# A change to a kernel

A Trainium2 kernel in Tile for eight cores. Each change is traced through the code before it is run; then its result is given, and at the end why.

## The inputs

From the reference program:

~~~python
D_MODEL = 1024
BATCH = 1
SEQ = 2048
DEPTH = 1
D_MIX = D_MODEL
D_POOL = D_MIX // 2
POOL_WINDOWS = (2, 4, 8, 16)
N_POOL_GROUPS = len(POOL_WINDOWS)
POOL_GROUP = D_POOL // N_POOL_GROUPS
D_CONV = D_MIX - D_POOL
CONV_WIDTH = 3
D_PROJ = D_POOL + 3 * D_CONV
N_EXPERTS = 16
N_EXPERT_GROUPS = 4
EXPERTS_PER_GROUP = N_EXPERTS // N_EXPERT_GROUPS
TOP_K = 2
D_EXPERT = D_MODEL // 2
EXPERT_BLOCK = 128
ALPHA = float((2 * DEPTH) ** 0.25)
BETA = float((8 * DEPTH) ** -0.25)
LN_EPS = 1e-5
kernel_name = "hybrid_pool_conv_grouped_moe_deepnorm"
_drawn_inputs = setup_float32
def setup_float32(seed: int = 0) -> dict:
    key = jax.random.key(0)
    ks = jax.random.split(key, 20)
    f32 = jnp.float32
    nrm = lambda k, shape: jax.random.normal(k, shape, f32)
    return {
        "x": nrm(ks[0], (BATCH, SEQ, D_MODEL)),
        "ln_in_g": 1.0 + 0.02 * nrm(ks[1], (D_MODEL,)),
        "ln_in_b": 0.02 * nrm(ks[2], (D_MODEL,)),
        "w_in": nrm(ks[3], (DEPTH, D_MODEL, D_PROJ)) * D_MODEL ** -0.5,
        "pool_w": nrm(ks[4], (DEPTH, N_POOL_GROUPS, POOL_GROUP, POOL_GROUP)) * POOL_GROUP ** -0.5,
        "pool_scale": 1.0 + 0.1 * nrm(ks[5], (DEPTH, D_POOL)),
        "conv_w": nrm(ks[6], (DEPTH, CONV_WIDTH, D_CONV)) * CONV_WIDTH ** -0.5,
        "conv_b": 0.02 * nrm(ks[7], (DEPTH, D_CONV)),
        "w_out": nrm(ks[8], (DEPTH, D_MIX, D_MODEL)) * (D_MIX ** -0.5 * BETA),
        "ln1_g": 1.0 + 0.02 * nrm(ks[9], (DEPTH, D_MODEL)),
        "ln1_b": 0.02 * nrm(ks[10], (DEPTH, D_MODEL)),
        "w_router": nrm(ks[11], (D_MODEL, N_EXPERTS)) * D_MODEL ** -0.5,
        "router_bias": 0.01 * nrm(ks[12], (N_EXPERTS,)),
        "exp_w1": nrm(ks[13], (DEPTH, N_EXPERTS, D_MODEL, D_EXPERT)) * D_MODEL ** -0.5,
        "exp_w3": nrm(ks[14], (DEPTH, N_EXPERTS, D_MODEL, D_EXPERT)) * D_MODEL ** -0.5,
        "exp_w2": nrm(ks[15], (DEPTH, N_EXPERTS, D_EXPERT, D_MODEL)) * (D_EXPERT ** -0.5 * BETA),
        "ln2_g": 1.0 + 0.02 * nrm(ks[16], (DEPTH, D_MODEL)),
        "ln2_b": 0.02 * nrm(ks[17], (DEPTH, D_MODEL)),
    }
def setup_float32(seed=0):
    import zlib
    import numpy as np
    out = dict(_drawn_inputs(seed))
    spreads = {}
    factors = {}
    for name, (base, spread) in spreads.items():
        noise = np.random.default_rng([zlib.crc32(name.encode()), seed]).standard_normal(out[name].shape)
        drawn = base * np.exp(spread * noise) if base else spread * noise
        out[name] = __import__('jax').numpy.asarray(drawn.astype(out[name].dtype))
    for name, factor in factors.items():
        out[name] = (out[name] * factor).astype(out[name].dtype)
    return out
def setup_inputs():
    return {k: jnp.asarray(v).astype(jnp.bfloat16) for k, v in setup_float32(0).items()}
~~~

## The kernel

This version passes the check below.

~~~python
import contextlib
import numpy as np
import concourse.bass as bass
from concourse import mybir
from concourse.replica_groups import get_cc_xor_peer_info
BF = mybir.dt.bfloat16
F32 = mybir.dt.float32
I32 = mybir.dt.int32
ALU = mybir.AluOpType
ACT = mybir.ActivationFunctionType
AX = mybir.AxisListType
G8 = [list(range(8))]
P = 128
D = 1024
T = 256
H = 16
TH = T + H
C = 48
NB = C // 16
SW = 8 * C + 2
NE = 16
ALPHA = float(2 ** 0.25)
EPS = 1e-5
WINS = (2, 4, 8, 16)
RSQRT_MAGIC = 1597463007.0
def input_shard_spec():
    return {}
def core_table():
    tab = np.zeros((8, P, 65), np.float32)
    for c in range(8):
        tab[c, :, 64] = 0.0 if c == 0 else 1.0
        for g, w in enumerate(WINS):
            for i in range(16):
                n = min(i + 1, w) if c == 0 else w
                tab[c, :, g * 16 + i] = 1.0 / n
    return tab
def const_tables():
    ident = np.eye(P, dtype=np.float32)
    su = np.triu(np.ones((P, P), np.float32), 1)
    ones = np.ones((P, P), np.float32)
    iota1 = np.tile(np.arange(1, C + 1, dtype=np.float32), (P, 1))
    tri = np.zeros((4, 4), np.float32)
    for e in range(4):
        for o in range(4):
            tri[e, o] = 1.0 if o < e else 0.0
    tri = np.tile(tri.reshape(1, 16), (P, 1))
    gk = np.tile(np.array([4, 3, 2, 1], np.float32), (P, 1))
    bits = np.array([ALPHA], np.float32).view(np.uint32)
    hi = float((bits & np.uint32(0xFFFF0000)).view(np.float32)[0])
    return np.concatenate([ident, su, ones, iota1, tri, gk, ident * hi, ident * (ALPHA - hi)], axis=1).astype(np.float32)
def kernel(tc, ins, outs):
    nc = tc.nc
    V = nc.vector
    out = outs[0]
    NCON = 5 * P + C + 20
    ctab = nc.inline_tensor(core_table(), name="core_tab")
    ktab = nc.inline_tensor(const_tables(), name="const_tab")
    with contextlib.ExitStack() as st:
        pw = st.enter_context(tc.sbuf_pool(name="wts", bufs=1))
        pc = st.enter_context(tc.sbuf_pool(name="consts", bufs=1))
        pa = st.enter_context(tc.sbuf_pool(name="acts", bufs=1))
        sb3 = st.enter_context(tc.sbuf_pool(name="stage", bufs=3))
        wk = st.enter_context(tc.sbuf_pool(name="work", bufs=2))
        pp = st.enter_context(tc.psum_pool(name="ps", bufs=2))
        x = ins["x"]
        xb = pa.tile([P, 6, D], BF, name="xb", tag="xb")
        xt = xb[:, 0:2]
        xn = xb[:, 2:4]
        xh = xb[:H, 4]
        xnh = xb[:H, 5]
        vec0 = pc.tile([16, P], BF, name="vec0")
        nc.sync.dma_start(out=vec0[0:8, :], in_=ins["ln_in_g"][:].rearrange("(k p) -> k p", p=P))
        nc.sync.dma_start(out=vec0[8:16, :], in_=ins["ln_in_b"][:].rearrange("(k p) -> k p", p=P))
        pid = nc.sync.partition_id()
        con = pc.tile([P, NCON], BF, name="con")
        nc.gpsimd.dma_start(out=con[:], in_=ktab[:, :])
        vecs = pc.tile([36, P], BF, name="vecs")
        row = 0
        for nm, n in (("ln1_g", 8), ("ln1_b", 8), ("pool_scale", 4), ("conv_w", 12), ("conv_b", 4)):
            a = ins[nm]
            if nm == "conv_w":
                src = a[0].rearrange("w (k p) -> (w k) p", p=P)
            else:
                src = a[0].rearrange("(k p) -> k p", p=P)
            nc.gpsimd.dma_start(out=vecs[row:row + n, :], in_=src)
            row += n
        ident = con[:, 0:P]
        su = con[:, P:2 * P]
        ones = con[:, 2 * P:3 * P]
        iota1 = con[:, 3 * P:3 * P + C]
        tri = con[:, 3 * P + C:3 * P + C + 16]
        gk = con[:, 3 * P + C + 16:3 * P + C + 20]
        alpha_hi = con[:, 3 * P + C + 20:4 * P + C + 20]
        alpha_lo = con[:, 4 * P + C + 20:5 * P + C + 20]
        idf = pc.tile([P, P], F32, name="idf")
        nc.sync.dma_start(out=xh, in_=x[0, bass.ds(((pid + 7) % 8) * T + (T - H), H), :])
        nc.sync.dma_start(out=xt[:, 0, :], in_=x[0, bass.ds(pid * T, P), :])
        nc.sync.dma_start(out=xt[:, 1, :], in_=x[0, bass.ds(pid * T + P, P), :])
        tab = pc.tile([P, 65], F32, name="tab")
        nc.sync.dma_start(out=tab[:], in_=ctab[bass.ds(pid, 1), :, :].rearrange("o p f -> p (o f)"))
        win = pw.tile([P, 8, 2048], BF, name="win", tag="big")
        wsrc = ins["w_in"][0].rearrange("(k p) f -> p k f", p=P)
        poolw = pc.tile([P, 4, P], BF, name="poolw")
        for lo in (0, 1536, 1024, 512):
            nc.sync.dma_start(out=win[:, :, lo:lo + 512], in_=wsrc[:, :, lo:lo + 512])
            if lo == 0:
                nc.sync.dma_start(out=poolw[:], in_=ins["pool_w"][0].rearrange("g c d -> c g d"))
        bc = {}
        def load_bc(nm):
            t_ = pc.tile([P, D], BF, name="bc_" + nm, tag="bc", bufs=3)
            a = ins[nm]
            a = a[:] if nm.startswith("ln_in") else a[0]
            nc.sync.dma_start(out=t_[:], in_=a.partition_broadcast(P))
            bc[nm] = t_
        load_bc("ln_in_g")
        load_bc("ln_in_b")
        wout = pw.tile([P, 8, D], BF, name="wout", tag="wout")
        for lo in (0, 512):
            nc.sync.dma_start(out=wout[:, :, lo:lo + 512], in_=ins["w_out"][0].rearrange("(k p) f -> p k f", p=P)[:, :, lo:lo + 512])
        wr = pc.tile([P, 8, NE], BF, name="wr")
        nc.sync.dma_start(out=wr[:], in_=ins["w_router"].rearrange("(k p) e -> p k e", p=P))
        rb = pc.tile([P, NE], BF, name="rb")
        nc.sync.dma_start(out=rb[:], in_=ins["router_bias"][:].partition_broadcast(P))
        w1 = [pw.tile([P, 8, 512], BF, name=f"w1_{j}") for j in range(2)]
        w3 = [pw.tile([P, 8, 512], BF, name=f"w3_{j}") for j in range(2)]
        w2 = [pw.tile([P, 4, D], BF, name=f"w2_{j}") for j in range(2)]
        load_bc("ln1_g")
        for j in range(2):
            if j == 1:
                load_bc("ln1_b")
            e = pid * 2 + j
            nc.sync.dma_start(out=w1[j][:], in_=ins["exp_w1"][0, bass.ds(e, 1)].rearrange("o (k p) f -> p (o k) f", p=P))
            nc.sync.dma_start(out=w3[j][:], in_=ins["exp_w3"][0, bass.ds(e, 1)].rearrange("o (k p) f -> p (o k) f", p=P))
            nc.sync.dma_start(out=w2[j][:], in_=ins["exp_w2"][0, bass.ds(e, 1)].rearrange("o (k p) f -> p (o k) f", p=P))
        load_bc("ln2_g")
        load_bc("ln2_b")
        one1 = pc.tile([1, P], F32, name="one1")
        V.memset(one1[:], 1.0)
        warm = pc.tile([1, 2], F32, name="warm")
        nc.scalar.activation(warm[:, 0:1], one1[:, 0:1], ACT.Exp)
        V.tensor_copy(idf[:], ident)
        R = [pp.tile([P, 512], F32, name=f"R{i}", tag=f"R{i}", bufs=1) for i in range(4)]
        Q = [pp.tile([P, 512], F32, name=f"Q{i}", tag=f"Q{i}", bufs=1) for i in range(2)]
        cnt = {"R": 0, "Q": 0}
        def nextR(ring=4, base=0):
            key = "R%d%d" % (ring, base)
            cnt[key] = cnt.get(key, 0) + 1
            return R[base + (cnt[key] - 1) % ring]
        def nextQ():
            cnt["Q"] += 1
            return Q[(cnt["Q"] - 1) % 2]
        def rsqrt(rs, var):
            v = wk.tile([P, 1], F32, name="rv")
            y = wk.tile([P, 1], F32, name="ry")
            a = wk.tile([P, 1], F32, name="ra")
            V.tensor_scalar(v[:], var, EPS, 256.0, ALU.add, ALU.mult)
            V.tensor_scalar(y[:].bitcast(I32), v[:].bitcast(I32), -0.5, RSQRT_MAGIC, ALU.mult, ALU.add)
            V.scalar_tensor_tensor(a[:], y[:], v[:], y[:], ALU.mult, ALU.mult)
            V.scalar_tensor_tensor(y[:], a[:], -3.0, y[:], ALU.add, ALU.mult)
            V.scalar_tensor_tensor(a[:], y[:], v[:], y[:], ALU.mult, ALU.mult)
            V.scalar_tensor_tensor(rs, a[:], -12.0, y[:], ALU.add, ALU.mult)
        v0T = pc.tile([P, 16], F32, name="v0T")
        vT = pc.tile([P, 36], F32, name="vT")
        hT = pa.tile([P, 8, TH], BF, name="hT")
        hres = [sb3.tile([P, D], F32, name=f"hres{t}", tag="st") for t in range(2)]
        mvi = pc.tile([P, 3, 2], F32, name="mvi")
        rsi = pc.tile([P, 3], F32, name="rsi")
        nmi = pc.tile([P, 3], F32, name="nmi")
        V.memset(mvi[:], 1.0)
        tv0 = pp.tile([P, 16], BF, name="tv0", tag="sm", bufs=2)
        nc.tensor.transpose(tv0[:], vec0[:, :], con[:16, 0:16])
        V.tensor_copy(v0T[:], tv0[:])
        def warm_pe(bank, n):
            for i in range(n):
                nc.tensor.matmul(bank[:, 0:384], ident, con[:, 0:384], start=True, stop=True)
        warm_pe(R[3], 18)
        def stats_in(i):
            if i == 1:
                nc.scalar.activation(xnh, xh, ACT.Identity, scale=-1.0 / (32 * D), accum_out=mvi[:H, 1, 0:1])
                nc.scalar.activation(xnh, xh, ACT.Square, scale=1.0 / 32, bias=mvi[:H, 1, 0:1], accum_out=mvi[:H, 1, 1:2])
            else:
                src = xt[:, i // 2, :]
                s6 = wk.tile([P, 2, 6], F32, name="s6")
                for q in range(2):
                    V.bn_stats(s6[:, q, :], src[:, q * 512:(q + 1) * 512])
                V.bn_aggr(mvi[:, i, :], s6[:])
            rsqrt(rsi[:, i:i + 1], mvi[:, i, 1:2])
            V.scalar_tensor_tensor(nmi[:, i:i + 1], mvi[:, i, 0:1], 32.0 if i == 1 else -1.0, rsi[:, i:i + 1], ALU.mult, ALU.mult)
        def norm_in(i):
            src, dst, p, lo = ((xt[:, 0, :], xn[:, 0, :], P, H), (xh, xnh, H, 0), (xt[:, 1, :], xn[:, 1, :], P, H + P))[i]
            if i != 1:
                V.tensor_scalar(dst[:, 0:512], src[:, 0:512], mvi[:p, i, 0:1], rsi[:p, i:i + 1], ALU.subtract, ALU.mult)
            lo_ = 0 if i == 1 else 512
            nc.scalar.activation(dst[:, lo_:D], src[:, lo_:D], ACT.Identity, scale=rsi[:p, i:i + 1], bias=nmi[:p, i:i + 1])
            tp = pp.tile([P, 8, P], BF, name="tp", tag="sm", bufs=2)
            for k in range(8):
                nc.tensor.transpose(tp[:, k, 0:p], dst[:, k * P:(k + 1) * P], con[:p, 0:p])
            if i == 1:
                th_ = wk.tile([P, 8, H], F32, name="th_", bufs=1)
                V.tensor_tensor(th_[:], tp[:, :, 0:H], v0T[:, 0:8].unsqueeze(2).to_broadcast([P, 8, H]), ALU.mult)
                V.tensor_tensor(th_[:], th_[:], v0T[:, 8:16].unsqueeze(2).to_broadcast([P, 8, H]), ALU.add)
                V.tensor_scalar(hT[:, :, 0:H], th_[:], tab[:, 64:65], None, ALU.mult)
                return
            for k in range(8):
                o_ = hT[:, k, lo:lo + p]
                if k % 2 == 0:
                    V.tensor_scalar(o_, tp[:, k, 0:p], v0T[:, k:k + 1], v0T[:, 8 + k:9 + k], ALU.mult, ALU.add)
                else:
                    nc.scalar.activation(o_, tp[:, k, 0:p], ACT.Identity, scale=v0T[:, k:k + 1], bias=v0T[:, 8 + k:9 + k])
        def residual_in(t):
            i = 2 * t
            nc.gpsimd.tensor_scalar(hres[t][:], xt[:, t, :], mvi[:, i, 0:1], rsi[:, i:i + 1], ALU.subtract, ALU.mult)
            nc.gpsimd.tensor_tensor(hres[t][:], hres[t][:], bc["ln_in_g"][:], ALU.mult)
            nc.gpsimd.tensor_tensor(hres[t][:], hres[t][:], bc["ln_in_b"][:], ALU.add)
        stats_in(1)
        stats_in(0)
        norm_in(0)
        norm_in(1)
        stats_in(2)
        norm_in(2)
        tv = pp.tile([P, 36], BF, name="tv", tag="sm", bufs=2)
        nc.tensor.transpose(tv[:], vecs[:, :], con[:36, 0:36])
        V.tensor_copy(vT[:], tv[:])
        vS = [pa.tile([P, TH], F32, name=f"vS{g}") for g in range(4)]
        zS = [pa.tile([P, TH], F32, name=f"zS{g}") for g in range(4)]
        catT = [pa.tile([P, 8, P], BF, name=f"catT{t}") for t in range(2)]
        def span(t):
            return (0, H + P) if t == 0 else (H + P, TH)
        def proj(ct, lo, hi):
            ps = nextR(2, 0 if lo < P else 2)
            for k in range(8):
                nc.tensor.matmul(ps[:, 0:hi - lo], win[:, k, ct * P:(ct + 1) * P], hT[:, k, lo:hi], start=(k == 0), stop=(k == 7))
            return ps
        pls = {}
        def pool_group(t, g):
            lo, hi = span(t)
            ps = proj(g, lo, hi)
            nc.scalar.copy(vS[g][:, lo:hi], ps[:, 0:hi - lo])
            b0 = t * P
            v = vS[g][:, b0:b0 + H + P]
            cur = v
            W = H + P
            for l in range(g + 1):
                sh = 1 << l
                lo_ = 2 * sh - 1
                nx = wk.tile([P, W], F32, name=f"s{l % 2}")
                V.tensor_tensor(nx[:, lo_:W], cur[:, lo_:W], cur[:, lo_ - sh:W - sh], ALU.add)
                cur = nx
            pl = wk.tile([P, P], BF, name="pl", bufs=7)
            V.scalar_tensor_tensor(pl[:], cur[:, H:W], 1.0 / WINS[g], v[:, H:W], ALU.mult, ALU.subtract)
            if t == 0:
                tm = wk.tile([P, H], F32, name="tm")
                V.tensor_tensor(tm[:], cur[:, H:2 * H], tab[:, g * 16:(g + 1) * 16], ALU.mult)
                V.tensor_tensor(pl[:, 0:H], tm[:], v[:, H:2 * H], ALU.subtract)
            pls[t, g] = pl
        def pool_mix(t, g):
            mx = nextR(2, 2 * t)
            nc.tensor.matmul(mx[:, 0:P], poolw[:, g, :], pls[t, g][:], start=True, stop=True)
            nc.scalar.activation(catT[t][:, g, :], mx[:, 0:P], ACT.Identity, scale=vT[:, 16 + g:17 + g])
        def conv_u(t, j):
            lo, hi = span(t)
            pu = proj(12 + j, lo, hi)
            nc.scalar.copy(zS[j][:, lo:hi], pu[:, 0:hi - lo])
        def conv_z(t, j):
            lo, hi = span(t)
            pz = proj(8 + j, lo, hi)
            V.tensor_tensor(zS[j][:, lo:hi], zS[j][:, lo:hi], pz[:, 0:hi - lo], ALU.mult)
        def conv_out(t, j):
            c0 = H + t * P
            z = zS[j]
            y = wk.tile([P, P], F32, name="y")
            nc.scalar.activation(y[:], z[:, c0:c0 + P], ACT.Identity, scale=vT[:, 28 + j:29 + j], bias=vT[:, 32 + j:33 + j])
            V.scalar_tensor_tensor(y[:], z[:, c0 - 1:c0 + P - 1], vT[:, 24 + j:25 + j], y[:], ALU.mult, ALU.add)
            V.scalar_tensor_tensor(y[:], z[:, c0 - 2:c0 + P - 2], vT[:, 20 + j:21 + j], y[:], ALU.mult, ALU.add)
            pb = proj(4 + j, c0, c0 + P)
            V.tensor_tensor(catT[t][:, 4 + j, :], y[:], pb[:, 0:P], ALU.mult)
        def each(f, t):
            for j in range(4):
                f(t, j)
        g32 = pc.tile([P, 8, NE], F32, name="g32")
        nc.gpsimd.tensor_tensor(g32[:], wr[:], vT[:, 0:8].unsqueeze(2).to_broadcast([P, 8, NE]), ALU.mult)
        b1b = pc.tile([P, 8], BF, name="b1b")
        nc.gpsimd.tensor_copy(b1b[:], vT[:, 8:16])
        bwr = pc.tile([1, NE], F32, name="bwr")
        def router_bias():
            pbw = pp.tile([P, NE], F32, name="pbw", tag="sm", bufs=2)
            for k in range(8):
                nc.tensor.matmul(pbw[0:1, :], b1b[:, k:k + 1], wr[:, k, :], start=(k == 0), stop=(k == 7))
            V.tensor_copy(bwr[:], pbw[0:1, :])
        x1 = [pa.tile([P, D], BF, name=f"x1_{t}") for t in range(2)]
        h1 = x1
        gate = [pa.tile([P, NE], F32, name=f"gate{t}") for t in range(2)]
        PA = [[pa.tile([P, 8, C], BF, name=f"PA{t}{j}") for j in range(2)] for t in range(2)]
        CT = [[pa.tile([P, NB, P], BF, name=f"CT{t}{j}") for j in range(2)] for t in range(2)]
        RX = [[None, None], [None, None]]
        rr = [None, None]
        def ln_tail(halves):
            s6 = wk.tile([P, 2, 6], F32, name="s6")
            for hf in range(2):
                V.bn_stats(s6[:, hf, :], halves[hf])
            mv = wk.tile([P, 2], F32, name="mv")
            V.bn_aggr(mv[:], s6[:])
            rs = wk.tile([P, 1], F32, name="rs")
            rsqrt(rs[:], mv[:, 1:2])
            nm = wk.tile([P, 1], F32, name="nm")
            V.scalar_tensor_tensor(nm[:], mv[:, 0:1], -1.0, rs[:], ALU.mult, ALU.mult)
            return mv, rs, nm
        def out_proj(t):
            pms = []
            for hf in range(2):
                pm = nextQ()
                for k in range(8):
                    nc.tensor.matmul(pm[:], catT[t][:, k, :], wout[:, k, hf * 512:(hf + 1) * 512], start=(k == 0), stop=(k == 7))
                pms.append(pm)
            return pms
        def ln_1(t, pms):
            r = rr[t] = hres[t]
            for hf in range(2):
                sl = slice(hf * 512, (hf + 1) * 512)
                V.scalar_tensor_tensor(r[:, sl], hres[t][:, sl], ALPHA, pms[hf][:], ALU.mult, ALU.add)
            mv, rs, nm = ln_tail([r[:, 0:512], r[:, 512:D]])
            V.tensor_scalar(r[:, 0:512], r[:, 0:512], mv[:, 0:1], rs[:, :], ALU.subtract, ALU.mult)
            nc.scalar.activation(r[:, 512:D], r[:, 512:D], ACT.Identity, scale=rs[:, :], bias=nm[:, :])
            nc.gpsimd.tensor_tensor(h1[t][:], r[:], bc["ln1_g"][:], ALU.mult)
            nc.gpsimd.tensor_tensor(h1[t][:], h1[t][:], bc["ln1_b"][:], ALU.add)
        RS = [None, None]
        SX = {}
        def route_logits(t):
            x1T = wk.tile([P, 8, P], F32, name="x1T", tag="xo", bufs=1)
            for q in range(2):
                tx = pp.tile([P, 4, P], F32, name="tx", tag="sm", bufs=2)
                for k in range(4):
                    nc.tensor.transpose(tx[:, k, :], rr[t][:, (4 * q + k) * P:(4 * q + k + 1) * P], idf[:])
                if q == 0:
                    V.tensor_copy(x1T[:, 0:4], tx[:])
                else:
                    nc.scalar.copy(x1T[:, 4:8], tx[:])
            plg = pp.tile([P, NE], F32, name="plg", tag="sm", bufs=2)
            for k in range(8):
                nc.tensor.matmul(plg[:], x1T[:, k, :], g32[:, k, :], start=(k == 0), stop=False)
            nc.tensor.matmul(plg[:], one1[:, :], bwr[:, :], start=False, stop=True)
            rt = lambda shape, nm, dt=F32: wk.tile(shape, dt, name=nm, bufs=1)
            mx = rt([P, 1], "mx")
            V.tensor_reduce(mx[:], plg[:], AX.X, ALU.max, negate=True)
            ex = rt([P, NE], "ex")
            sm = rt([P, 1], "smx")
            nc.scalar.activation(ex[:], plg[:], ACT.Exp, bias=mx[:], accum_out=sm[:])
            V.reciprocal(sm[:], sm[:])
            pr = rt([P, NE], "pr")
            V.tensor_scalar(pr[:], ex[:], sm[:], None, ALU.mult)
            sel = rt([P, NE], "sel")
            V.tensor_tensor(sel[:], pr[:], rb[:], ALU.add)
            s4 = sel[:].rearrange("p (g e) -> p g e", e=4)
            pairs = rt([P, 4, 6], "pairs")
            V.tensor_tensor(pairs[:, :, 0:3], s4[:, :, 0:3], s4[:, :, 1:4], ALU.add)
            V.tensor_tensor(pairs[:, :, 3:5], s4[:, :, 0:2], s4[:, :, 2:4], ALU.add)
            V.tensor_tensor(pairs[:, :, 5:6], s4[:, :, 0:1], s4[:, :, 3:4], ALU.add)
            gs = rt([P, 4], "gs")
            V.tensor_reduce(gs[:], pairs[:], AX.X, ALU.max)
            oth = s4.unsqueeze(2).to_broadcast([P, 4, 4, 4])
            own = s4.unsqueeze(3).to_broadcast([P, 4, 4, 4])
            cmp = rt([P, 4, 4, 4], "cmp")
            V.tensor_tensor(cmp[:], oth, own, ALU.is_gt)
            ceq = rt([P, 4, 4, 4], "ceq")
            V.tensor_tensor(ceq[:], oth, own, ALU.is_equal)
            gm = rt([P, 1], "gm")
            V.tensor_reduce(gm[:], gs[:], AX.X, ALU.max)
            ceqf = ceq[:].rearrange("p g e o -> p g (e o)")
            V.tensor_tensor(ceqf, ceqf, tri.unsqueeze(1).to_broadcast([P, 4, 16]), ALU.mult)
            V.scalar_tensor_tensor(gs[:], gs[:], gm[:], gk, ALU.is_equal, ALU.mult)
            V.tensor_tensor(cmp[:], cmp[:], ceq[:], ALU.add)
            gm2 = rt([P, 1], "gm2")
            V.tensor_reduce(gm2[:], gs[:], AX.X, ALU.max)
            nb = rt([P, 4, 4], "nb")
            V.tensor_reduce(nb[:], cmp[:], AX.X, ALU.add)
            V.tensor_scalar(gs[:], gs[:], gm2[:], None, ALU.is_equal)
            mg = rt([P, 4, 4], "mg")
            V.tensor_scalar(mg[:], nb[:], 2.0, None, ALU.is_lt)
            M = rt([P, NE], "M", BF)
            V.tensor_tensor(M[:].rearrange("p (g e) -> p g e", e=4), mg[:], gs[:].unsqueeze(2).to_broadcast([P, 4, 4]), ALU.mult)
            RS[t] = pr, M
        def route_rank(t):
            pr, M = RS[t]
            rt = lambda shape, nm, dt=F32: wk.tile(shape, dt, name=nm, bufs=1)
            prk = pp.tile([P, 2, NE], F32, name="prk", tag="sm", bufs=2)
            nc.tensor.matmul(prk[:, 0, :], su, M[:], start=True, stop=True)
            nc.tensor.matmul(prk[:, 1, :], ones, M[:], start=True, stop=True)
            rk = rt([P, NE], "rk", BF)
            V.scalar_tensor_tensor(rk[:], prk[:, 0, :], 1.0, M[:], ALU.add, ALU.mult)
            rkv = rk[:].rearrange("p (r j) -> p r j", j=2)
            cnv = prk[:, 1, :].rearrange("p (r j) -> p r j", j=2)
            for j in range(2):
                V.tensor_tensor(PA[t][j][:], iota1.unsqueeze(1).to_broadcast([P, 8, C]), rkv[:, :, j].unsqueeze(2).to_broadcast([P, 8, C]), ALU.is_equal)
                SX[t, j] = sb3.tile([P, 8, SW], BF, name=f"SX{t}{j}", tag="st")
                nc.scalar.copy(SX[t, j][:, :, 8 * C:SW], cnv)
            pmk = rt([P, NE], "pmk")
            V.tensor_tensor(pmk[:], pr[:], M[:], ALU.mult)
            den = rt([P, 1], "den")
            V.tensor_reduce(den[:], pmk[:], AX.X, ALU.add)
            V.reciprocal(den[:], den[:])
            V.tensor_scalar(gate[t][:], pmk[:], den[:], 0.5, ALU.mult, ALU.mult)
        def dispatch(t, j, ks):
            for k in ks:
                pd = (nextQ() if (t, j) == (1, 1) else nextR())[:, 0:8 * C]
                nc.tensor.matmul(pd, x1[t][:, k * P:(k + 1) * P], PA[t][j][:].rearrange("p r c -> p (r c)"), start=True, stop=True)
                o_ = SX[t, j][:, :, k * C:(k + 1) * C]
                pv = pd.rearrange("p (r c) -> p r c", c=C)
                if k % 8 in (1, 3, 6):
                    V.tensor_copy(o_, pv)
                else:
                    nc.scalar.copy(o_, pv)
        def dispatch_send(t, j):
            if t == 1 and j == 1:
                RX[t][j] = gath[:, 1].rearrange("p r d -> p (r d)")[:, 0:8 * SW].rearrange("p (r f) -> p r f", r=8)
            else:
                RX[t][j] = pa.tile([P, 8, SW], BF, name=f"RX{t}{j}", tag="rx", bufs=3)[:]
            with tc.collective(replica_groups=G8, shared_outs=[RX[t][j]], sems=1) as cc:
                (recv,) = cc.sems
                cc.remote_dma_broadcast_einops(RX[t][j], SX[t, j][:], remote_sem=recv, rearrange="R p S f -> S p R f")
                cc.wait_inc(recv, 16, acquire=[RX[t][j]])
        def combine_weights(t):
            gv = gate[t][:].rearrange("p (r j) -> p r j", j=2)
            for j in range(2):
                PG = wk.tile([P, NB, 8, 16], BF, name="PG")
                V.tensor_tensor(PG[:].rearrange("p b r a -> p r b a"), PA[t][j][:].rearrange("p r (b a) -> p r b a", a=16), gv[:, :, j].unsqueeze(2).unsqueeze(3).to_broadcast([P, 8, NB, 16]), ALU.mult)
                pt = pp.tile([P, NB, P], BF, name="pt", tag="sm", bufs=2)
                for b in range(NB):
                    nc.tensor.transpose(pt[:, b], PG[:, b].rearrange("p r a -> p (r a)"), ident)
                V.tensor_copy(CT[t][j][:], pt[:])
        each(pool_group, 0)
        each(conv_u, 0)
        each(conv_z, 0)
        residual_in(0)
        each(pool_mix, 0)
        each(conv_out, 0)
        pms0 = out_proj(0)
        ln_1(0, pms0)
        each(pool_group, 1)
        each(conv_u, 1)
        each(conv_z, 1)
        residual_in(1)
        router_bias()
        each(pool_mix, 1)
        each(conv_out, 1)
        gath = pw.tile([P, 2, 8, D], BF, name="gath", tag="big")
        RY = [None, None]
        nt = pa.tile([1, 4], I32, name="nt")
        nf = pa.tile([1, 4], F32, name="nf")
        zero = {}
        for t in range(2):
            RY[t] = (pw.tile([P, 2, NB, D], BF, name="RY0", tag="wout") if t == 0 else
                     pa.tile([P, 2, NB, D], BF, name="RY1", tag="xb"))
        def nodep(inst, on):
            tc.add_manual_dep(inst.ins, on.ins.name, mybir.DependencyInfo(mybir.DependencyClass.NoSync, mybir.DependencyReason.DATA), reason="shape register")
        SR = {}
        def expert_sizes(t):
            V.tensor_reduce(nf[:, 2 * t:2 * t + 2], RX[t][0][0:1, :, 8 * C:SW].rearrange("p r c -> p c r"), AX.X, ALU.max)
            V.tensor_scalar(nt[:, 2 * t:2 * t + 2], nf[:, 2 * t:2 * t + 2], 2.0, float(C), ALU.max, ALU.min)
            _, ns = nc.values_load_multi_w_load_instructions(nt[0:1, 2 * t:2 * t + 2], engines=[mybir.EngineType.PE], min_val=2, max_val=C, skip_runtime_bounds_check_because="clamped to 2..C by the instruction above")
            for j in range(2):
                n = ns[j]
                u = 2 * t + j
                sr = [nc.tensor.shape_register(3 * u + i) for i in range(3)]
                SR[u] = sr, nc.tensor.move_shape(sr, [[(1, n), (SW, 8)], [(1, n), (C, 8)], [(1, (n + 31) // 64 * 510 + 2), (1, 1)]])
        hids = {}
        def expert_up(t, j, hts):
            u = 2 * t + j
            X = RX[t][j]
            sr, ms = SR[u]
            if u not in hids:
                hids[u] = wk.tile([P, 4, NB, 8, 16], BF, name="hid")
            hid = hids[u]
            for ht in hts:
                hs = slice(ht * P, (ht + 1) * P)
                p1, p3 = (nextR()[:, 0:8 * C].rearrange("p (r c) -> p r c", c=C) for _ in range(2))
                for pt, w in ((p1, w1), (p3, w3)):
                    for k in range(8):
                        mm = nc.tensor.matmul(pt.shape_from_register(sr[1]), w[j][:, k, hs], X[:, :, k * C:(k + 1) * C].shape_from_register(sr[0]), start=(k == 0), stop=(k == 7))
                        nodep(mm, ms)
                th = wk.tile([P, 8, C], F32, name="th")
                nc.scalar.activation(th[:], p1, ACT.Tanh, scale=0.5)
                V.scalar_tensor_tensor(th[:], th[:], 1.0, p1, ALU.add, ALU.mult)
                V.tensor_tensor(hid[:, ht].rearrange("p b r a -> p r b a"), th[:].rearrange("p r (b a) -> p r b a", a=16), p3.rearrange("p r (b a) -> p r b a", a=16), ALU.mult)
        SY = {}
        def expert_down(t, j, groups):
            u = 2 * t + j
            hid = hids[u]
            sr, ms = SR[u]
            if u not in SY:
                SY[u] = sb3.tile([P, NB, D], BF, name=f"SY{t}{j}", tag="st")
            for g in groups:
                b, hf = g // 2, g % 2
                sl = slice(hf * 512, (hf + 1) * 512)
                py = nextQ()
                for k in range(4):
                    lhsT = hid[:, k, b].rearrange("p r a -> p (r a)")
                    if b == 2:
                        mm = nc.tensor.matmul(py[:].shape_from_register(sr[2]), lhsT, w2[j][:, k, sl].shape_from_register(sr[2]), start=(k == 0), stop=(k == 3))
                        nodep(mm, ms)
                    else:
                        nc.tensor.matmul(py[:], lhsT, w2[j][:, k, sl], start=(k == 0), stop=(k == 3))
                (nc.scalar.copy if hf == 0 else V.tensor_copy)(SY[u][:, b, sl], py[:])
        def expert_send(t, j):
            u = 2 * t + j
            dst = RY[t][:, j]
            with tc.collective(replica_groups=G8, shared_outs=[dst], sems=1) as cc:
                (recv,) = cc.sems
                cc.remote_dma_broadcast_einops(dst, SY[u][:], remote_sem=recv, rearrange="R (S a) b c -> S (R a) b c")
                cc.wait_inc(recv, 16, acquire=[dst])
        pfs = {}
        def combine(t, js):
            for hf in range(2):
                if (t, hf) not in pfs:
                    pfs[t, hf] = nextR()
                pf = pfs[t, hf]
                if 0 in js:
                    for q, al in enumerate((alpha_hi, alpha_lo)):
                        nc.tensor.matmul(pf[:], al, h1[t][:, hf * 512:(hf + 1) * 512], start=(q == 0), stop=False)
                for j in js:
                    for b in range(NB):
                        nc.tensor.matmul(pf[:], CT[t][j][:, b, :], RY[t][:, j, b, hf * 512:(hf + 1) * 512], start=False, stop=(j == 1 and b == NB - 1))
        def send_to_rank0(cc, recv, dst, src, rows):
            for arm in tc.SwitchCoreId([mybir.EngineType.Pool, mybir.EngineType.SP], n=128):
                r = arm.logical % 8
                if r == 0:
                    n = sum(bin(get_cc_xor_peer_info(arm.logical ^ q, q, node_id_4=arm.node_id_4).peer_dma_mask).count("1") for q in range(1, 8))
                    cc.wait_entry_barrier(synchronizes=[dst])
                    cc.wait_inc(recv, n, acquire=[dst])
                    nc.sync.dma_start(out=rows[:, 0], in_=src)
                    nc.sync.dma_start(out=rows[:, 1:8], in_=dst[:, 1:8])
                else:
                    to = get_cc_xor_peer_info(arm.logical, r, node_id_4=arm.node_id_4)
                    cc.remote_dma(dst[:, r], src, remote_sem=recv, pid=to.peer_pid, routing_id=to.peer_routing_id, dma_engine_mask=to.peer_dma_mask)
        def finish_half(t):
            mv, rs, nm = ln_tail([pfs[t, 0][:], pfs[t, 1][:]])
            xo = wk.tile([P, D], BF, name="xo", tag="xo", bufs=1)
            orow = out[0].rearrange("(r t p) f -> t p r f", p=P, t=2)[t]
            with tc.collective(replica_groups=G8, shared_outs=[gath[:, t]], sems=2, stream=f"rank0_{t}") as cc:
                for hf in range(2):
                    sl = slice(hf * 512, (hf + 1) * 512)
                    if hf == 0:
                        V.tensor_scalar(xo[:, sl], pfs[t, 0][:], mv[:, 0:1], rs[:, :], ALU.subtract, ALU.mult)
                    else:
                        nc.scalar.activation(xo[:, sl], pfs[t, 1][:], ACT.Identity, scale=rs[:, :], bias=nm[:, :])
                    V.tensor_tensor(xo[:, sl], xo[:, sl], bc["ln2_g"][:, sl], ALU.mult)
                    V.tensor_tensor(xo[:, sl], xo[:, sl], bc["ln2_b"][:, sl], ALU.add)
                    g_ = gath[:, t, :, sl]
                    send_to_rank0(cc, cc.sems[hf], g_, xo[:, sl], orow[:, :, sl])
        with tc.manual_schedule(engines={mybir.EngineType.PE}):
            route_logits(0)
            pms1 = out_proj(1)
            route_rank(0)
            dispatch(0, 0, range(8))
            dispatch_send(0, 0)
            dispatch(0, 1, range(8))
            dispatch_send(0, 1)
            expert_sizes(0)
            ln_1(1, pms1)
            route_logits(1)
            expert_up(0, 0, range(4))
            route_rank(1)
            for q in range(4):
                dispatch(1, 0, (2 * q, 2 * q + 1))
                expert_down(0, 0, (q,))
            dispatch_send(1, 0)
            expert_down(0, 0, (4, 5))
            expert_send(0, 0)
            for q in range(4):
                expert_up(0, 1, (q,))
                dispatch(1, 1, (2 * q, 2 * q + 1))
            dispatch_send(1, 1)
            combine_weights(0)
            expert_sizes(1)
            expert_down(0, 1, range(6))
            expert_send(0, 1)
            expert_up(1, 0, range(4))
            combine(0, range(2))
            finish_half(0)
            expert_down(1, 0, range(6))
            expert_send(1, 0)
            combine_weights(1)
            expert_up(1, 1, range(4))
            expert_down(1, 1, range(6))
            expert_send(1, 1)
            combine(1, (0,))
            combine(1, (1,))
            finish_half(1)
~~~

## The check

Each version is built for the chip and then run in the instruction-level simulator with its race detector on. The run must end, and the outputs must be finite and agree with the reference within bounds. A version can fail by a data race, a semaphore race, a deadlock, NaN or inf, wrong values, a read of memory that it has not written, or a refusal by the build. The simulator fills memory that was never written with NaN and refuses most reads of bytes that still belong to an earlier tile. Tile gives a tile its slot at its first write; tiles of one tag take their slots in the order in which the code first writes them, while other ready work may be reordered; a deadlock over slots is found when the kernel is built.

## Change 1, to the kernel above

~~~diff
--- before.py
+++ after.py
@@ -71,6 +71,9 @@
         vec0 = pc.tile([16, P], BF, name="vec0")
         nc.sync.dma_start(out=vec0[0:8, :], in_=ins["ln_in_g"][:].rearrange("(k p) -> k p", p=P))
         nc.sync.dma_start(out=vec0[8:16, :], in_=ins["ln_in_b"][:].rearrange("(k p) -> k p", p=P))
+        lrow = xb[32:33, 4:6]
+        nc.sync.dma_start(out=lrow[:, 0, :], in_=ins["ln_in_g"][:].rearrange("(o d) -> o d", o=1))
+        nc.sync.dma_start(out=lrow[:, 1, :], in_=ins["ln_in_b"][:].rearrange("(o d) -> o d", o=1))
         pid = nc.sync.partition_id()
         con = pc.tile([P, NCON], BF, name="con")
         nc.gpsimd.dma_start(out=con[:], in_=ktab[:, :])
@@ -105,15 +108,13 @@
             nc.sync.dma_start(out=win[:, :, lo:lo + 512], in_=wsrc[:, :, lo:lo + 512])
             if lo == 0:
                 nc.sync.dma_start(out=poolw[:], in_=ins["pool_w"][0].rearrange("g c d -> c g d"))
-        bc = {}
+        bc = {nm: pc.tile([P, D], BF, name="bc_" + nm, tag="bc", bufs=3) for nm in ("ln_in_g", "ln_in_b")}
         def load_bc(nm):
             t_ = pc.tile([P, D], BF, name="bc_" + nm, tag="bc", bufs=3)
             a = ins[nm]
             a = a[:] if nm.startswith("ln_in") else a[0]
             nc.sync.dma_start(out=t_[:], in_=a.partition_broadcast(P))
             bc[nm] = t_
-        load_bc("ln_in_g")
-        load_bc("ln_in_b")
         wout = pw.tile([P, 8, D], BF, name="wout", tag="wout")
         for lo in (0, 512):
             nc.sync.dma_start(out=wout[:, :, lo:lo + 512], in_=ins["w_out"][0].rearrange("(k p) f -> p k f", p=P)[:, :, lo:lo + 512])
@@ -173,7 +174,14 @@
         def warm_pe(bank, n):
             for i in range(n):
                 nc.tensor.matmul(bank[:, 0:384], ident, con[:, 0:384], start=True, stop=True)
-        warm_pe(R[3], 18)
+        warm_pe(R[3], 8)
+        for q, nm in enumerate(("ln_in_g", "ln_in_b")):
+            for hf in range(2):
+                sl = slice(hf * 512, (hf + 1) * 512)
+                pb_ = nextQ()
+                nc.tensor.matmul(pb_[:], con[32:33, 2 * P:3 * P], lrow[:, q, sl], start=True, stop=True)
+                nc.scalar.copy(bc[nm][:, sl], pb_[:])
+        warm_pe(R[3], 6)
         def stats_in(i):
             if i == 1:
                 nc.scalar.activation(xnh, xh, ACT.Identity, scale=-1.0 / (32 * D), accum_out=mvi[:H, 1, 0:1])
@@ -270,8 +278,14 @@
             z = zS[j]
             y = wk.tile([P, P], F32, name="y")
             nc.scalar.activation(y[:], z[:, c0:c0 + P], ACT.Identity, scale=vT[:, 28 + j:29 + j], bias=vT[:, 32 + j:33 + j])
-            V.scalar_tensor_tensor(y[:], z[:, c0 - 1:c0 + P - 1], vT[:, 24 + j:25 + j], y[:], ALU.mult, ALU.add)
-            V.scalar_tensor_tensor(y[:], z[:, c0 - 2:c0 + P - 2], vT[:, 20 + j:21 + j], y[:], ALU.mult, ALU.add)
+            for sh, w in ((1, 24), (2, 20)):
+                zs = z[:, c0 - sh:c0 + P - sh]
+                if t == 0:
+                    V.scalar_tensor_tensor(y[:], zs, vT[:, w + j:w + j + 1], y[:], ALU.mult, ALU.add)
+                else:
+                    yt = wk.tile([P, P], F32, name="yt")
+                    nc.gpsimd.tensor_scalar(yt[:], zs, vT[:, w + j:w + j + 1], None, ALU.mult)
+                    nc.gpsimd.tensor_tensor(y[:], y[:], yt[:], ALU.add)
             pb = proj(4 + j, c0, c0 + P)
             V.tensor_tensor(catT[t][:, 4 + j, :], y[:], pb[:, 0:P], ALU.mult)
         def each(f, t):
@@ -405,7 +419,7 @@
                 nc.tensor.matmul(pd, x1[t][:, k * P:(k + 1) * P], PA[t][j][:].rearrange("p r c -> p (r c)"), start=True, stop=True)
                 o_ = SX[t, j][:, :, k * C:(k + 1) * C]
                 pv = pd.rearrange("p (r c) -> p r c", c=C)
-                if k % 8 in (1, 3, 6):
+                if k % 8 in ((1, 3, 6) if t == 0 else (2, 5)):
                     V.tensor_copy(o_, pv)
                 else:
                     nc.scalar.copy(o_, pv)
@@ -433,15 +447,16 @@
         residual_in(0)
         each(pool_mix, 0)
         each(conv_out, 0)
-        pms0 = out_proj(0)
-        ln_1(0, pms0)
         each(pool_group, 1)
         each(conv_u, 1)
-        each(conv_z, 1)
         residual_in(1)
         router_bias()
-        each(pool_mix, 1)
-        each(conv_out, 1)
+        with tc.manual_schedule(engines={mybir.EngineType.PE}):
+            pms0 = out_proj(0)
+            ln_1(0, pms0)
+            each(conv_z, 1)
+            each(pool_mix, 1)
+            each(conv_out, 1)
         gath = pw.tile([P, 2, 8, D], BF, name="gath", tag="big")
         RY = [None, None]
         nt = pa.tile([1, 4], I32, name="nt")
@@ -546,16 +561,17 @@
                     V.tensor_tensor(xo[:, sl], xo[:, sl], bc["ln2_b"][:, sl], ALU.add)
                     g_ = gath[:, t, :, sl]
                     send_to_rank0(cc, cc.sems[hf], g_, xo[:, sl], orow[:, :, sl])
-        with tc.manual_schedule(engines={mybir.EngineType.PE}):
+        with tc.manual_schedule(engines={mybir.EngineType.PE, mybir.EngineType.DVE}):
             route_logits(0)
             pms1 = out_proj(1)
             route_rank(0)
             dispatch(0, 0, range(8))
             dispatch_send(0, 0)
+            ln_1(1, pms1)
             dispatch(0, 1, range(8))
             dispatch_send(0, 1)
+        with tc.manual_schedule(engines={mybir.EngineType.PE}):
             expert_sizes(0)
-            ln_1(1, pms1)
             route_logits(1)
             expert_up(0, 0, range(4))
             route_rank(1)
~~~

### Trace

**Step 1. Hunks in order.**
- Hunk 1: `lrow = xb[32:33, 4:6]`, with two SP DMAs putting ln_in_g and ln_in_b on partition 32, slots 4 and 5 of `xb`.
- Hunk 2: `bc` now starts with two `pc.tile(... tag="bc", bufs=3)` entries; `load_bc("ln_in_g")` and `load_bc("ln_in_b")` are removed.
- Hunk 3: the warm-up is split 8 + 6 in `R[3]`; four K=1 matmuls go to Q banks, and ScalarE copies them into `bc["ln_in_g"]` and `bc["ln_in_b"]`.
- Hunk 4: for t=1, two conv taps go to GpSimd through a new work tag `yt`.
- Hunk 5: dispatch copies for t=1 use DVE for k in (2, 5).
- Hunk 6: `out_proj(0)`, `ln_1(0)`, `conv_z(1)`, `pool_mix(1)` and `conv_out(1)` move into a PE manual schedule.
- Hunk 7: the first part of the tail is manual on PE and DVE, and `ln_1(1, pms1)` moves between `dispatch(0, 0)` and `dispatch(0, 1)`.

**Step 2. Does lrow overlap xh or xnh?** `xh = xb[:H, 4]` and `xnh = xb[:H, 5]` cover partitions 0 to 15. `lrow` is partition 32 only. `xt` and `xn` use slots 0 to 3. The bytes are disjoint, and both halves of `lrow` are written by DMA before the matmul reads them. `lrow[:, 0, :]` is [1, 1024], and the source rearranged to "o d" is [1, 1024]. The later `RY1` tile of tag "xb" follows the release of all `xb` accessors. Nothing is wrong here.

**Step 3. Are the K=1 matmuls legal?** `con[32:33, 2 * P:3 * P]` is [1, 128], row 32 of the ones block; `lrow[:, q, sl]` is [1, 512] on the same partition 32. The Trainium skill's TensorE page asks operand starts at 0/32/64/96, and 32 qualifies. The output is [128, 512] fp32, exactly one bank. The product of 1.0 and a bf16 value is exact, so the bf16 copy restores the vector on all 128 partitions.

**Step 4. Are the Q banks safe?** The calls give Q0, Q1, Q0, Q1. The third matmul must follow the ScalarE read of the first; Tile tracks that as WAR on the bank. Every matmul here has `start=True, stop=True`, so stale written-bits do not matter. The count ends at 4, so `out_proj(0)` starts at Q0 again. The row tile at 32 and a later row tile at 0 on one bank are separated by the ScalarE read, so the PSUM page's warning about row tiles does not bite.

**Step 5. Who takes the three "bc" slots?** A tile gets its slot at its first write, not at `tile()`. The six tiles of the tag have these first writes, in code order:
1. `load_bc("ln1_g")`, before the weight loop.
2. `load_bc("ln1_b")`, inside `if j == 1`.
3. `load_bc("ln2_g")`, after the loop.
4. `load_bc("ln2_b")`, next.
5. `nc.scalar.copy(bc["ln_in_g"][:, sl], pb_[:])`, after `warm_pe(R[3], 8)`.
6. The same copy for `ln_in_b`.

In the old code the ln_in pair came first, then `ln1_g`; `ln1_b` waited for `residual_in` to finish with `ln_in_g`. The dict comprehension keeps the old `tile()` order, but it writes nothing. So the slots go to ln1_g, ln1_b and ln2_g.

**Step 6. Can any of those three be released before ln_in_g is written?** The fourth tile, ln2_b, needs one of them to be free.
- `ln1_g` is last read by `nc.gpsimd.tensor_tensor(h1[t][:], r[:], bc["ln1_g"][:], ALU.mult)` for t=1.
- `ln1_b` is last read one line later.
- `ln2_g` is last read in `finish_half(1)`.

In `ln_1`, `r = rr[t] = hres[t]`, and `hres[t]` is the product of `residual_in(t)`, which reads `bc["ln_in_g"][:]` and `bc["ln_in_b"][:]`. Those hold data only after first writes 5 and 6, which follow first write 4 in the tag order. The cycle is: ln2_b waits for the release of ln1_g; that waits for `ln_1(1)`; that waits for `residual_in(1)`; that waits for the write of ln_in_g; that waits for a slot behind ln2_b.

**Step 7. Would a different order rescue it?** Suppose the copies could bypass ln2_b. They would still need slots, and ln1_g, ln1_b and ln2_g already hold all three ahead of them. By the stated rule on first-write order the cycle is certain, and a slot deadlock is found while the kernel is built.

**Step 8. GpSimd taps.** `zS[j]`, `vT`, `y` and `yt` are all SBUF, so GpSimd's lack of a PSUM port is not met. `yt` is written by the multiply before the add reads it; the page's warning on Q7 cores concerns different partitions, and here each core reads its own. The arithmetic is the same two products and sums. `yt` costs 2 x 512 bytes per partition.

**Step 9. Pool tiles and the reordering.** `pl` has `bufs=7`. Four tiles from t=0 are consumed by `each(pool_mix, 0)`, which still precedes `each(pool_group, 1)`; the eighth write waits for an already consumable tile. `conv_z(1)` multiplies `zS` after `conv_u(1)` filled it. `proj` for t=1 rotates R[2] and R[3] in call order. No second cycle appears.

**Step 10. The DVE manual order.** `ln_1(1)` reads `pms1`, issued on PE before `route_rank(0)`, so its inputs do not wait on the later `dispatch(0, 1)`. `SX[0, 0]` takes the third "st" slot and `SX[0, 1]` takes that of `hres0`, which is free after `route_logits(0)` and the gpsimd `h1[0]` work. The k in (2, 5) change only swaps the copying engine. These hunks close.

**Step 11. Weighing.** One fault stands, and it holds on every schedule: moving the ln_in writes behind the four `load_bc` writes leaves a three-slot tag with a circular wait. Operand rules, space and values show no earlier fault. The forecast is a slot deadlock reported when the kernel is built, before any simulation.

Verdict before the run: it deadlocks (chance of passing: 4 in 100).

### Result

The version deadlocked.

~~~text
concourse.bass_interp.DeadlockException: Deadlock detected!
Tile gath_815 (needed by I-1540, InstRemoteDMABroadcastHostgenTriggerAnt from kernel.py::553) is waiting for a slot of tag 'big' of pool 'wts' (bufs=1); all of that tag's slots are held by win_134.
Tile bc_ln2_b_168 (needed by I-169, InstDMACopy from kernel.py::116) is waiting for a slot of tag 'bc' of pool 'consts' (bufs=3); all of that tag's slots are held by bc_ln1_b_161, bc_ln1_g_156, bc_ln2_g_166.
If the tiles on a line above must be live at the same time, raise bufs= for their tag or give some of them another tag.
Core 0, ins I-202, InstTensorCopy from kernel.py::183 deadlocked waiting for instruction I-169, InstDMACopy from kernel.py::116 to start in instruction I-202
Core 0, ins I-204, InstTensorCopy from kernel.py::183 deadlocked waiting for instruction I-169, InstDMACopy from kernel.py::116 to start in instruction I-204
Core 0, ins I-205, InstMatmult from kernel.py::182 deadlocked waiting for instruction I-202, InstTensorCopy from kernel.py::183 to complete in instruction I-205
Core 0, ins I-206, InstTensorCopy from kernel.py::183 deadlocked waiting for instruction I-205, InstMatmult from kernel.py::182 to complete in instruction I-206
Core 0, ins I-206, InstTensorCopy from kernel.py::183 deadlocked waiting for instruction I-202, InstTensorCopy from kernel.py::183 to start in instruction I-206
Core 0, ins I-207, InstMatmult from kernel.py::182 deadlocked waiting for instruction I-204, InstTensorCopy from kernel.py::183 to complete in instruction I-207
Core 0, ins I-208, InstTensorCopy from kernel.py::183 deadlocked waiting for instruction I-207, InstMatmult from kernel.py::182 to complete in instruction I-208
Core 0, ins I-208, InstTensorCopy from kernel.py::183 deadlocked waiting for instruction I-202, InstTensorCopy from kernel.py::183 to start in instruction I-208
[cut]
~~~

## Trying a fix

Step 5 found the order and Step 6 the cycle: `bc_ln2_b_168` waits while `bc_ln1_b_161`, `bc_ln1_g_156` and `bc_ln2_g_166` hold all three slots, and copies I-202 and I-204 wait for I-169. The repair tried here writes the ln_in pair first again; reordering loads needs no fourth slot.

~~~diff
--- before.py
+++ after.py
@@ -126,14 +126,9 @@
         w3 = [pw.tile([P, 8, 512], BF, name=f"w3_{j}") for j in range(2)]
         w2 = [pw.tile([P, 4, D], BF, name=f"w2_{j}") for j in range(2)]
-        load_bc("ln1_g")
         for j in range(2):
-            if j == 1:
-                load_bc("ln1_b")
             e = pid * 2 + j
             nc.sync.dma_start(out=w1[j][:], in_=ins["exp_w1"][0, bass.ds(e, 1)].rearrange("o (k p) f -> p (o k) f", p=P))
             nc.sync.dma_start(out=w3[j][:], in_=ins["exp_w3"][0, bass.ds(e, 1)].rearrange("o (k p) f -> p (o k) f", p=P))
             nc.sync.dma_start(out=w2[j][:], in_=ins["exp_w2"][0, bass.ds(e, 1)].rearrange("o (k p) f -> p (o k) f", p=P))
-        load_bc("ln2_g")
-        load_bc("ln2_b")
         one1 = pc.tile([1, P], F32, name="one1")
         V.memset(one1[:], 1.0)
@@ -183,4 +178,6 @@
                 nc.scalar.copy(bc[nm][:, sl], pb_[:])
         warm_pe(R[3], 6)
+        for nm in ("ln1_g", "ln1_b", "ln2_g", "ln2_b"):
+            load_bc(nm)
         def stats_in(i):
             if i == 1:
~~~

First writes become ln_in_g, ln_in_b, ln1_g, ln1_b, ln2_g, ln2_b, as in the kernel that passed. `ln1_b` and `ln2_g` wait only for `residual_in(1)`, and `ln2_b` for the last read of `ln1_g` in `ln_1(1)`; none of these needs a later tile. No byte is added. The remaining risk is a second fault that the build never reached, in the manual DVE order, the GpSimd taps or the row-32 matmuls; tracing them shows none. Chance of passing: 84 in 100.

The patched version passed the check.

The pass confirms that the new order of first writes removes the slot deadlock and that nothing hidden behind it fails the check; the patched version was not run on a chip. The patch cures the fault and keeps every part of the change. It gives up only the old places of the four loads, which now stand after all the expert weight loads. The other hunks passed together, and none was tested alone.

## Why change 1 failed

The deciding rule is the check's: Tile gives a slot at a tile's first write, and tiles of one tag are first written in code order, so a `tile()` call in a dict comprehension reserves nothing. In the first passing kernel `load_bc("ln_in_g")` and `load_bc("ln_in_b")` stood before `load_bc("ln1_g")`, and that order protected the tag.

The gath line is likely a follow-on: the stalled copies hold up the later PE work that reads `win`.

On a chip. The build stops while the instructions are being ordered, so no program exists and nothing reaches a chip.

The trace in hindsight. Steps 5 and 6 decided it and hold: the list of six first writes, then the circle through `ln_1(1)` and `residual_in(1)`. The trace did not foresee the wait of gath for the slot of `win`, which is likely secondary, since it is gone in the patched version with no line of that tag changed. The closures of steps 2, 3 and 4, with the operands on partition 32, and of steps 8 to 10 agree with the simulator's pass, because those lines still stand in the patched version.

To carry over. When a load is replaced by a later computed write, list the first writes of every tile of that tag in code order, because an early `tile()` call reserves no slot. Then check that each tile that must wait can get its slot from a tile whose last reader does not depend on a write queued behind it.
